# A change to a kernel

A Trainium2 kernel in Tile for eight cores. Each change is traced through the code before it is run; then its result is given, and at the end why.

## The inputs

From the reference program:

~~~python
D_MODEL = 2048
BATCH = 1
SEQ = 512
DEPTH = 1
D_MIX = D_MODEL
D_FOURIER = D_MIX // 2
N_FOURIER_GROUPS = 4
FOURIER_GROUP = D_FOURIER // N_FOURIER_GROUPS
D_MLSTM = D_MIX - D_FOURIER
N_MLSTM_HEADS = 4
HEAD_V = D_MLSTM // N_MLSTM_HEADS
HEAD_QK = HEAD_V // 2
D_QK = N_MLSTM_HEADS * HEAD_QK
N_GATES = 4 * N_MLSTM_HEADS
D_IN = D_FOURIER + 2 * D_QK + 2 * D_MLSTM + N_GATES
CHUNK = 64
D_FF = 5632
CONV_W = 3
N_MOD = 6
EPS = 1e-6
M_INIT = -1e30
kernel_name = "hybrid_fnet_mlstm_convffn_adaln_block"
_drawn_inputs = setup_float32
def setup_float32(seed: int = 0) -> dict:
    key = jax.random.key(0)
    ks = jax.random.split(key, 20)
    f32 = jnp.float32
    H = N_MLSTM_HEADS
    x = jax.random.normal(ks[0], (BATCH, SEQ, D_MODEL), f32)
    c = jax.random.normal(ks[1], (BATCH, D_MODEL), f32)
    w_ada = jax.random.normal(ks[2], (D_MODEL, N_MOD * D_MODEL), f32) * (0.5 * D_MODEL ** -0.5)
    b_ada = 0.02 * jax.random.normal(ks[3], (N_MOD * D_MODEL,), f32)
    norm1_w = 1.0 + 0.02 * jax.random.normal(ks[4], (D_MODEL,), f32)
    w_in = jax.random.normal(ks[5], (D_MODEL, D_IN), f32) * (D_MODEL ** -0.5)
    bi_f = -1.0 + 0.1 * jax.random.normal(ks[6], (H,), f32)
    bf_f = jnp.linspace(3.0, 6.0, H, dtype=f32) + 0.1 * jax.random.normal(ks[7], (H,), f32)
    bi_b = -1.0 + 0.1 * jax.random.normal(ks[8], (H,), f32)
    bf_b = jnp.linspace(3.0, 6.0, H, dtype=f32) + 0.1 * jax.random.normal(ks[9], (H,), f32)
    b_gates = jnp.concatenate([bi_f, bf_f, bi_b, bf_b])
    mlstm_norm_w = 1.0 + 0.02 * jax.random.normal(ks[10], (D_MLSTM,), f32)
    w_out = jax.random.normal(ks[11], (D_MIX, D_MODEL), f32) * (D_MIX ** -0.5)
    norm2_w = 1.0 + 0.02 * jax.random.normal(ks[12], (D_MODEL,), f32)
    w_up = jax.random.normal(ks[13], (D_MODEL, 2 * D_FF), f32) * (D_MODEL ** -0.5)
    w_conv = jax.random.normal(ks[14], (CONV_W, 2 * D_FF), f32) * (CONV_W ** -0.5)
    b_conv = 0.02 * jax.random.normal(ks[15], (2 * D_FF,), f32)
    w_down = jax.random.normal(ks[16], (D_FF, D_MODEL), f32) * (D_FF ** -0.5)
    norm_f_w = 1.0 + 0.02 * jax.random.normal(ks[17], (D_MODEL,), f32)
    return {"x": x, "c": c, "w_ada": w_ada, "b_ada": b_ada, "norm1_w": norm1_w,
            "w_in": w_in, "b_gates": b_gates, "mlstm_norm_w": mlstm_norm_w, "w_out": w_out,
            "norm2_w": norm2_w, "w_up": w_up, "w_conv": w_conv, "b_conv": b_conv,
            "w_down": w_down, "norm_f_w": norm_f_w}
def setup_float32(seed=0):
    import zlib
    import numpy as np
    out = dict(_drawn_inputs(seed))
    spreads = {}
    factors = {'norm1_w': 8.0, 'mlstm_norm_w': 27.951, 'norm2_w': 8.0, 'b_conv': 8.0, 'norm_f_w': 8.182}
    for name, (base, spread) in spreads.items():
        noise = np.random.default_rng([zlib.crc32(name.encode()), seed]).standard_normal(out[name].shape)
        drawn = base * np.exp(spread * noise) if base else spread * noise
        out[name] = __import__('jax').numpy.asarray(drawn.astype(out[name].dtype))
    for name, factor in factors.items():
        out[name] = (out[name] * factor).astype(out[name].dtype)
    return out
def setup_inputs():
    return {k: jnp.asarray(v).astype(jnp.bfloat16) for k, v in setup_float32(0).items()}
~~~

## The kernel

This version passes the check below. Parts that the changes do not touch are left out, as marked.

~~~python
import ml_dtypes
import numpy as np
import concourse.bass as bass
from concourse import mybir
BF = mybir.dt.bfloat16
F32 = mybir.dt.float32
ALU = mybir.AluOpType
ACT = mybir.ActivationFunctionType
GROUPS = [list(range(8))]
AXES = ("core_a", "core_b", "hbm")
EPS = 1e-6
P = 128
# ... lines 13 to 38 left out
def kernel(tc, ins, outs):
# ... lines 40 to 44 left out
    def allgather(dst, src, pat):
        with tc.collective(replica_groups=GROUPS, shared_outs=[dst], sems=1) as cc:
            (recv,) = cc.sems
            inc = cc.remote_dma_broadcast_einops(dst, src, remote_sem=recv, repeat=pat)
            cc.wait_inc(recv, inc, acquire=[dst])
    history = []
    small = []
    def load(out_, in_, depth=3, after=None):
        i = nc.sync.dma_start(out=out_, in_=in_)
        if after is not None:
            tc.add_manual_dep(
                getattr(i, "ins", i),
                after.name,
# ... lines 58 to 60 left out
        if len(history) >= depth:
            tc.add_manual_dep(
                getattr(i, "ins", i),
# ... lines 64 to 67 left out
        history.append(getattr(i, "ins", i))
# ... lines 69 to 71 left out
    def alltoall(dst, src, pat="R P S F -> S P R F"):
        with tc.collective(replica_groups=GROUPS, shared_outs=[dst], sems=1) as cc:
            (recv,) = cc.sems
            inc = cc.remote_dma_broadcast_einops(dst, src, remote_sem=recv, rearrange=pat)
            cc.wait_inc(recv, inc, acquire=[dst])
    ET = mybir.EngineType
    with (
        tc.manual_schedule(engines={ET.PE, ET.SP, ET.Pool, ET.Activation, ET.DVE}),
        tc.sbuf_pool(name="keep", bufs=1) as kp,
        tc.psum_pool(name="pacc", bufs=4) as pacc,
        tc.psum_pool(name="ptp", bufs=2) as ptp,
        tc.psum_pool(name="psm", bufs=2) as psm,
    ):
# ... lines 85 to 87 left out
        pidg = nc.gpsimd.partition_id()
        identb = kp.tile([P, 128], BF, name="identb")
        cst = kp.tile([P, 4, 512], BF, name="cst")
        cgsg = kp.tile([P, 2, 2, 256], BF, name="cgsg")
        ftab = kp.tile([P, 5, 128], F32, name="ftab")
        identf, tri_le, tri_ge = ftab[:, 0, :], ftab[:, 1, :], ftab[:, 2, :]
        ones_f = kp.tile([P, 128], F32, name="ones_f")
        ones_b = kp.tile([P, 128], BF, name="ones_b")
        eps_t = kp.tile([P, 1], F32, name="eps_t")
# ... lines 97 to 102 stand in the diff
        vec2 = kp.tile([P, 4, NCH], F32, name="vec2")
        bg = kp.tile([P, 16], BF, name="bg")
        nfw = kp.tile([P, 256], BF, name="nfw")
        mnw = kp.tile([P, 128], BF, name="mnw")
        modv = kp.tile([P, 12], F32, name="modv")
        sc = kp.tile([P, 16, 2], BF, name="sc")
        scf = kp.tile([P, 16], F32, name="scf")
        wout = kp.tile([P, 16, 256], BF, name="wout")
        wcs = kp.tile([P, 8, 2, 256], BF, name="wcs")
        wup = kp.tile([P, 16, 1472], BF, name="wup")
        xq = kp.tile([P, 2, 8, 260], F32, name="xq")
        xo = kp.tile([P, 4, 256], BF, name="xo")
        xoT = kp.tile([P, 2, 512], BF, name="xoT")
        nc.sync.dma_start(out=identb[:], in_=d_bf[:, 0:128])
        nc.sync.dma_start(out=rt1[0:16, :], in_=ins["c"].rearrange("o (k p) -> (o k) p", p=128))
        nc.scalar.dma_start(
            out=rt1[16:28, :],
            in_=ins["b_ada"].rearrange("(i r q) -> i r q", i=6, r=8)[:, bass.ds(pida, 1), :].rearrange(
# ... lines 121 to 123 left out
        nc.scalar.dma_start(out=rt1[28:44, :], in_=ins["norm1_w"].rearrange("(k p) -> k p", p=128))
        nc.scalar.dma_start(
            out=rt1[44:46, :], in_=ins["norm2_w"][bass.ds(pida * 256, 256)].rearrange("(h p) -> h p", p=128)
        )
        nc.scalar.dma_start(out=bg[:], in_=ins["b_gates"][:].unsqueeze(0).to_broadcast([P, 16]))
        wsrc = ins["w_in"].rearrange("(k p) c -> p k c", p=128)
        with (
            tc.sbuf_pool(name="wada", bufs=2) as wap,
            tc.sbuf_pool(name="ph1", bufs=1) as p1,
        ):
            ada_tiles = {}
            ada_src = ins["w_ada"].rearrange("(k p) c -> p k c", p=128)
            def load_ada(i, n=4, pool=None, after=None):
                t = (pool or wap).tile([P, 16, 256], BF, name="wada")
                s = 16 // n
                for q in range(n):
                    load(
                        t[:, s * q : s * q + s, :],
                        ada_src[:, s * q : s * q + s, bass.ds(pid * 256 + i * 2048, 256)],
                        after=after if q == 0 else None,
                    )
                ada_tiles[i] = t
            def calc_ada(i):
                t = ada_tiles[i]
                ps = psm.tile([P, 2, 2], F32, name="sm")
                for h in range(2):
                    for k in range(16):
                        nc.tensor.matmul(
                            ps[:, h, :],
                            lhsT=(t[k // 8][:, k % 8] if i == 5 else t[:, k])[:, h * 128 : h * 128 + 128],
                            rhs=sc[:, k, :],
                            start=(k == 0),
                            stop=(k == 15),
                        )
                mo = modv[:, 2 * i : 2 * i + 2]
                nc.vector.tensor_add(mo, ps[:, :, 0], vec1[:, 16 + 2 * i : 18 + 2 * i])
                nc.vector.tensor_add(mo, mo, ps[:, :, 1])
            wg = p1.tile([P, 16, 16], BF, name="wg")
            wqk = p1.tile([P, 16, 128], BF, name="wqk")
            wuvo = p1.tile([P, 16, 384], BF, name="wuvo")
            xT = p1.tile([P, 16, 512], BF, name="xT")
            pb = p1.tile([P, 4, 384], BF, name="pb")
            px_cm = tc.sbuf_pool(name="px", bufs=1)
# ... lines 167 to 205 left out
            def load_up(c0, c1, after=None):
                for q in range(4):
                    for v in range(2):
                        load(
                            wup[:, 4 * q : 4 * q + 4, 768 * v + c0 : 768 * v + c1],
                            upsrc[:, 4 * q : 4 * q + 4, bass.ds(pid * FF + v * 5632 + c0, c1 - c0)],
                            after=after if q == 0 and v == 0 else None,
                        )
# ... lines 214 to 221 left out
            g1 = p1.tile([P, 16], F32, name="g1")
# ... lines 223 to 234 left out
            def warm(n, src):
                t = pacc.tile([P, 512], F32, name="acc")
                for _ in range(n):
                    nc.tensor.matmul(t[:], lhsT=identb[:], rhs=src, start=True, stop=True)
            x_tile(0)
            x_tile(1)
            wrm = kp.tile([P, 1], F32, name="wrm")
# ... lines 242 to 266 left out
            pm_cm = tc.sbuf_pool(name="pm", bufs=1, reuse_waits="tile")
            pm_ = pm_cm.__enter__()
# ... lines 269 to 302 left out
            hdv = pidv // 2
# ... lines 304 to 309 left out
                pgs = psm.tile([P, 16], F32, name="sm")
# ... lines 311 to 356 left out
            Dm = [pm_.tile([P, 4, 512], BF, name=f"Dm{d}") for d in range(2)]
            zer = pm_.tile([P, 4], F32, name="zer")
            nc.gpsimd.memset(zer[:], 0.0)
            ex = pm_.tile([P, 2, 4], F32, name="ex")
            def forget_rows():
                nc.vector.scalar_tensor_tensor(
                    out=lf[:], in0=fg[:], scalar=0.0, in1=ea[:], op0=ALU.min, op1=ALU.subtract
                )
                for d in range(2):
                    rev = slice(None) if d == 0 else slice(None, None, -1)
                    nc.vector.tensor_tensor_scan(
                        out=ex[:, d, rev],
                        data0=lf[:, d, rev],
                        data1=zer[:],
                        initial=0.0,
                        op0=ALU.add,
                        op1=ALU.add,
                    )
                nc.vector.tensor_tensor(out=ex[:], in0=ex[:], in1=lf[:], op=ALU.subtract)
            def forget_sums():
                pf = psm.tile([P, 2, 4], F32, name="sm")
                for d, tri in enumerate((tri_le, tri_ge)):
                    nc.tensor.matmul(pf[:, d, :], lhsT=tri, rhs=lf[:, d, :], start=True, stop=False)
                    nc.tensor.matmul(pf[:, d, :], lhsT=ones_f[:], rhs=ex[:, d, :], start=False, stop=True)
                nc.vector.tensor_copy(Fc[:], pf[:])
                for d in range(2):
                    nc.vector.tensor_tensor(out=av[:, d, :], in0=gI[d], in1=Fc[:, d, :], op=ALU.subtract)
            def scan_rows(d):
                pr = ptp.tile([1, 512], F32, name="tp")
                for i in range(4):
                    nc.tensor.transpose(pr[0:1, i * 128 : i * 128 + 128], av[:, d, i : i + 1], identf)
                arow = pm_.tile([1, 512], F32, name="arow")
                nc.scalar.copy(arow[:], pr[:])
# ... lines 390 to 398 left out
            def row_max(d):
                nmb = ptp.tile([P, 512], F32, name="tp")
                nc.tensor.matmul(nmb[:], lhsT=nones[:], rhs=mrow[d][:], start=True, stop=True)
                nmd = pm_.tile([P, 4, 128], F32, name="nmd", bufs=2)
                nmb4 = nmb[:].rearrange("p (i c) -> p i c", i=4)
                nc.vector.tensor_tensor(
                    out=nmd[:], in0=nmb4, in1=ftab[:, 3 + d, :].unsqueeze(1).to_broadcast([P, 4, 128]), op=ALU.add
                )
                for i in range(4):
                    lo, hi = ((i + 1) * 128, 512) if d == 0 else (0, i * 128)
                    if hi > lo:
                        nc.scalar.activation(Dm[d][:, i, lo:hi], nmb[:, lo:hi], ACT.Exp, bias=av[:, d, i : i + 1])
                    nc.scalar.activation(
                        Dm[d][:, i, i * 128 : i * 128 + 128], nmd[:, i, :], ACT.Exp, bias=av[:, d, i : i + 1]
                    )
                return nmb4
            def guard(d, nmb4):
                mdg_ = pm_.tile([P, 512], F32, name="mdg")
                mdg = mdg_[:].rearrange("p (i c) -> p i c", i=4)
                nc.vector.tensor_tensor(out=mdg, in0=nmb4, in1=identf.unsqueeze(1).to_broadcast([P, 4, 128]), op=ALU.mult)
                nc.vector.reduce_sum(emv[:, d, :], mdg, axis=mybir.AxisListType.X)
                nc.vector.tensor_tensor(out=emv[:, d, :], in0=emv[:, d, :], in1=Fc[:, d, :], op=ALU.subtract)
                nc.scalar.activation(emv[:, d, :], emv[:, d, :], ACT.Exp)
            def scale_v(k0, k1):
                for k in range(k0, k1):
# ... lines 424 to 429 stand in the diff
            pq_ = pacc.tile([P, 512], F32, name="acc")
            for k in range(16):
                nc.tensor.matmul(pq_[:], lhsT=qkh[:, k, :], rhs=xT[:, k, :], start=(k == 0), stop=False)
                nc.tensor.matmul(pq_[:], lhsT=qkl[:, k, :], rhs=xT[:, k, :], start=False, stop=(k == 15))
                if k == 5:
                    gates_shift()
                    pg = psm.tile([P, 4, 32], F32, name="sm")
                if 6 <= k < 10:
                    gates_tile(pg, k - 6)
                if k == 9:
                    gates(pg)
                    nc.scalar.activation(ea[:], fg[:], ACT.Abs)
                    nc.scalar.activation(ea[:], ea[:], ACT.Exp, scale=-1.0)
                    nc.scalar.activation(ea[:], ea[:], ACT.Ln, bias=1.0)
                    nc.scalar.activation(wrm[:], eps_t[:], ACT.Exp)
                if k == 12:
                    prx = ptp.tile([P, 512], F32, name="tp")
                    for e in range(2):
                        nc.tensor.matmul(
                            prx[:], lhsT=ones_b[:], rhs=rxd[:, e].rearrange("p i c -> p (i c)"), start=(e == 0), stop=(e == 1)
                        )
                    nc.vector.tensor_copy(rxb[:], prx[:])
                if k == 13:
                    psw = psm.tile([P, 2, 3, 2], F32, name="sm")
                    shift_half(0)
                    psq = psm.tile([P, 2], F32, name="sm")
                    for kk in range(16):
                        nc.tensor.matmul(psq[:], lhsT=wqk[:, kk, :], rhs=shl[:, kk, :], start=(kk == 0), stop=(kk == 15))
# ... lines 458 to 464 stand in the diff
                cs_ = slice(c0, c0 + 256)
                nc.vector.tensor_tensor(out=qf[:, cs_], in0=pq_[:, cs_], in1=rxb[:, cs_], op=ALU.mult)
                nc.scalar.activation(qhl[:, 0, cs_], qf[:, cs_], ACT.Identity, bias=sw[:, 0:1])
            for c0 in (0, 256):
                cs_ = slice(c0, c0 + 256)
                nc.vector.scalar_tensor_tensor(
                    out=qhl[:, 1, cs_], in0=qf[:, cs_], scalar=sw[:, 0:1], in1=qhl[:, 0, cs_], op0=ALU.add, op1=ALU.subtract
                )
            qks = xq[:].rearrange("p n r f -> p (n r f)")[:, 0:4096].bitcast(BF).rearrange("p (r f) -> p r f", r=8)
            allgather(qks, qhl[:].rearrange("p a t -> p (a t)"), "R p f -> S p R f")
            Pm = Dm
            for i in range(4):
                pa = pacc.tile([P, 384], F32, name="acc")
                for k in range(16):
                    nc.tensor.matmul(
                        pa[:], lhsT=xT[:, k, i * 128 : i * 128 + 128], rhs=wuvo[:, k, :], start=(k == 0), stop=(k == 15)
# ... lines 481 to 487 stand in the diff
                        sw2 = p1.tile([P, 2, 3], F32, name="sw2")
                        nc.vector.reduce_sum(sw2[:], psw[:], axis=mybir.AxisListType.X)
                        nc.vector.tensor_tensor(out=sw[:, 1:4], in0=sw2[:, 0, :], in1=sw2[:, 1, :], op=ALU.add)
                        for h in range(2):
                            tp = ptp.tile([P, 512], BF, name="tp")
                            for t in range(4):
                                nc.tensor.transpose(tp[:, t * 128 : t * 128 + 128], xo[:, t, h * 128 : h * 128 + 128], identb[:])
                            nc.scalar.copy(xoT[:, h, :], tp[:])
                        dgbs = []
                        for m in range(3):
# ... lines 498 to 511 stand in the diff
                        nc.tensor.matmul(pbr[:, m * 128 : m * 128 + 128], lhsT=ones_b[:], rhs=dgbs[m][:], start=True, stop=True)
                    nc.scalar.copy(brow[:], pbr[:])
                nc.vector.scalar_tensor_tensor(
                    out=pb[:, i, :], in0=pa[:], scalar=rx[:, i : i + 1], in1=brow[:], op0=ALU.mult, op1=ALU.add
                )
                if i == 0:
# ... lines 518 to 534 stand in the diff
                        for n, (a, b) in enumerate(((0, 0), (0, 1), (1, 0))):
                            nc.tensor.matmul(
                                st[:], lhsT=qk[:, 1, a, t * 128 : t * 128 + 128], rhs=qk[:, 0, b, :], start=(n == 0), stop=(n == 2)
                            )
                        for d in range(2):
                            lo, hi = (t * 128, 512) if d == 0 else (0, (t + 1) * 128)
                            nc.vector.scalar_tensor_tensor(
# ... lines 542 to 545 left out
                                op0=ALU.mult,
                                op1=ALU.mult,
                            )
                    guard(1, n1)
                    sgo = pm_.tile([P, 4, 128], F32, name="nmd", bufs=2)
                    nc.scalar.activation(sgo[:, 0:3], pb[:, 0:3, 256:384], ACT.Tanh, scale=0.5)
# ... lines 552 to 558 stand in the diff
                pw = pool.tile([P, 2, 256], F32, name="tp" if pool is ptp else "acc")
                for a in range(2):
                    for t in range(2):
                        nc.tensor.matmul(
                            pw[:, a, :],
                            lhsT=cgsg[:, a, t, hf * 128 : hf * 128 + 128],
                            rhs=wout[:, 2 * g + t, :],
                            start=(t == 0),
                            stop=(t == 1),
                        )
                folds[r] = pw
            def fold_out(r, engine):
                if engine == "v":
# ... lines 572 to 578 stand in the diff
            def pv_lists(j):
                return ((0, list(range(0, j + 1))), (1, list(range(j, 4))))
            pden = psm.tile([P, 2, 4], F32, name="sm")
            for j in range(4):
                for d, tl in pv_lists(j):
                    for n, i in enumerate(tl):
                        nc.tensor.matmul(
                            pden[:, d, j : j + 1],
                            lhsT=Pm[d][:, i, j * 128 : j * 128 + 128],
                            rhs=ones_b[:, 0:1],
# ... lines 589 to 592 left out
            for j in range(4):
                pv = pacc.tile([P, 2, 128], F32, name="acc")
                for d, tl in pv_lists(j):
                    for n, i in enumerate(tl):
# ... lines 597 to 604 left out
            dn = pm_.tile([P, 2, 4], F32, name="dn")
            nc.vector.scalar_tensor_tensor(out=dn[:], in0=pden[:], scalar=-1.0, in1=emv[:], op0=ALU.mult, op1=ALU.max)
            nc.vector.tensor_tensor(out=dn[:], in0=dn[:], in1=pden[:], op=ALU.max)
            nc.vector.reciprocal(dn[:], dn[:])
            hss = kp.tile([P, 4], F32, name="hss")
            hjk = pm_.tile([P, 128], BF, name="hjk")
            hfa = pm_.tile([P, 4, 128], F32, name="nmd", bufs=2)
            for j in range(4):
                nc.scalar.mul(hfa[:, j, :], pvs[j][:, 0, :], dn[:, 0, j : j + 1])
                nc.vector.scalar_tensor_tensor(
                    out=hfa[:, j, :], in0=pvs[j][:, 1, :], scalar=dn[:, 1, j : j + 1], in1=hfa[:, j, :], op0=ALU.mult, op1=ALU.add
                )
# ... lines 617 to 623 stand in the diff
            fab = kp.tile([P, 512], BF, name="fab")
            fabs = kp.tile([P, 8, 512], BF, name="fabs")
            fold(0)
            for r in range(1, 5):
# ... lines 628 to 639 stand in the diff
            cc_cm = tc.collective(replica_groups=GROUPS, shared_outs=[hsg[:], sh2g[:], fabs[:], hgs[:]], sems=4)
            cc = cc_cm.__enter__()
            def send(n, dst, src):
                inc = cc.remote_dma_broadcast_einops(dst, src, remote_sem=cc.sems[n], repeat="R p f -> S p R f")
                cc.wait_inc(cc.sems[n], inc, acquire=[dst])
            send(0, hsg[:], hss[:])
            send(1, sh2g[:], sh2[:])
            send(2, fabs[:], fab[:])
            fold_out(0, "s")
# ... lines 649 to 661 stand in the diff
                hg = pm_.tile([P, 128], BF, name="hg", bufs=2)
                nc.vector.scalar_tensor_tensor(
                    out=hg[:], in0=hfa[:, j, :], scalar=hr[:, j : j + 1], in1=sgo[:, j, :], op0=ALU.mult, op1=ALU.mult
                )
                nc.tensor.transpose(tph[:, j * 128 : j * 128 + 128], hg[:], identb[:])
# ... lines 667 to 679 stand in the diff
            x1T = p2.tile([P, 2, 512], BF, name="x1T")
            pw_cm = tc.sbuf_pool(name="pw", bufs=1)
            pw = pw_cm.__enter__()
# ... lines 683 to 690 left out
            pbt = psm.tile([P, NCH], F32, name="sm")
# ... lines 692 to 701 left out
            nc.tensor.transpose(tps[:, 0:44], rt2[0:44, :], identb[0:44, 0:44])
            nc.vector.tensor_copy(vec2[:], tps[:, 0:44].rearrange("p (a m) -> p a m", a=4))
            for n in range(2):
# ... lines 705 to 707 left out
                for r in range(8):
                    nc.tensor.matmul(pE[:, 0:257], lhsT=wcs[:, r, 0, ns], rhs=fabs[:, r, 0:257], start=(r == 0), stop=(r == 7))
                for r in range(8):
                    nc.tensor.matmul(pO[:, 0:255], lhsT=wcs[:, r, 1, ns], rhs=fabs[:, r, 257:512], start=(r == 0), stop=(r == 7))
                ev = pw.tile([P, 257], F32, name=f"ev{n}")
                nc.scalar.copy(ev[:], pE[:, 0:257])
                y = pw.tile([P, 512], F32, name=f"y{n}")
                nc.vector.tensor_tensor(out=y[:, 1:256], in0=ev[:, 1:256], in1=pO[:, 0:255], op=ALU.subtract)
                nc.vector.tensor_tensor(out=y[:, 511:256:-1], in0=ev[:, 1:256], in1=pO[:, 0:255], op=ALU.add)
                nc.scalar.copy(y[:, 0:257:256], ev[:, 0:257:256])
                nc.vector.scalar_tensor_tensor(
                    out=y[:], in0=y[:], scalar=modv[:, 4 + n : 5 + n], in1=xoT[:, n, :], op0=ALU.mult, op1=ALU.add
                )
                z_ = pw.tile([P, 512], F32, name=f"yg{n}")
                nc.scalar.mul(z_[:], y[:], g2[:, n : n + 1])
# ... lines 723 to 725 left out
            ssq = p2.tile([P, 4], F32, name="ssq")
            ssg = p2.tile([P, 8, 4], F32, name="ssg")
# ... lines 728 to 733 left out
            with tc.collective(replica_groups=GROUPS, shared_outs=[xgs[0], xgs[1], ssg[:]], sems=3) as cc:
                incs = []
                for n in range(2):
# ... lines 737 to 741 left out
                    nc.vector.scalar_tensor_tensor(
                        out=pay[:], in0=pm1[:], scalar=gg[:, n : n + 1], in1=yg[n][:], op0=ALU.mult, op1=ALU.add
# ... lines 744 to 747 left out
                    nc.vector.scalar_tensor_tensor(
                        out=x1T[:, n, :], in0=pm1[:], scalar=modv[:, 4 + n : 5 + n], in1=yp[n][:], op0=ALU.mult, op1=ALU.add
                    )
# ... lines 751 to 756 stand in the diff
                for i in range(4):
                    for n in range(2):
                        nc.tensor.matmul(
# ... lines 760 to 766 stand in the diff
                cc.wait_inc(cc.sems[2], incs[2], acquire=[ssg[:]])
            pw_cm.__exit__(None, None, None)
            pt_cm = tc.sbuf_pool(name="pt", bufs=1, reuse_waits="tile")
            pt = pt_cm.__enter__()
            act = pt.tile([P, 6, 512], BF, name="act")
            nc.vector.memset(act[0:64, 5, :], 0.0)
            pus = {}
            up_last = [None]
            def up_mm(m, n):
                if m not in pus:
                    pus[m] = pacc.tile([P, 512], F32, name="acc")
                for r in range(8):
                    up_last[0] = nc.tensor.matmul(
                        pus[m][:], lhsT=up_w(2 * r + n, m), rhs=xgs[n][:, r, :], start=(n == 0 and r == 0), stop=(n == 1 and r == 7)
                    )
            first = (0, 6, 1, 7)
            cb = p2.tile([P, NCH], F32, name="cb")
            z = p2.tile([P, NCH, 514], BF, name="z")
            nc.vector.tensor_add(cb[:], vec2[:, 1, :], vec2[:, 2, :])
            nc.vector.tensor_add(cb[:], cb[:], vec2[:, 3, :])
            def conv_consts(ranges):
# ... lines 788 to 790 left out
                            beta(m)
                for a, b in ranges:
                    nc.vector.tensor_tensor(out=cb[:, a:b], in0=cb[:, a:b], in1=pbt[:, a:b], op=ALU.mult)
# ... lines 794 to 801 stand in the diff
                    for q in range(2):
                        load(
                            wdn[:, k, q * 1024 : q * 1024 + 1024],
                            ins["w_down"][k * 128 : k * 128 + 128, q * 1024 : q * 1024 + 1024],
                            after=after if k == 0 and q == 0 else None,
                        )
# ... lines 808 to 818 stand in the diff
            def conv(m):
                t1 = pt.tile([P, 512], F32, name="t1", bufs=2)
                nc.scalar.activation(
                    t1[:], z[:, m, 1:513], ACT.Identity, scale=vec2[:, 2, m : m + 1], bias=cb[:, m : m + 1]
                )
                nc.vector.scalar_tensor_tensor(
                    out=t1[:], in0=z[:, m, 0:512], scalar=vec2[:, 1, m : m + 1], in1=t1[:], op0=ALU.mult, op1=ALU.add
                )
                u = pt.tile([P, 512], BF, name="u", bufs=2)
                nc.vector.scalar_tensor_tensor(
                    out=u[:], in0=z[:, m, 2:514], scalar=vec2[:, 3, m : m + 1], in1=t1[:], op0=ALU.mult, op1=ALU.add
# ... lines 830 to 832 left out
            def finish_tile(m):
                u = conv(m)
                if m < 5:
                    sil[m] = pt.tile([P, 512], BF, name="sa", bufs=2)
                    nc.scalar.activation(sil[m][:], u[:], ACT.Silu)
                elif m == 5:
                    s5 = pt.tile([P, 512], BF, name="sa", bufs=2)
                    nc.scalar.activation(s5[64:128, :], u[0:64, :], ACT.Silu)
                    nc.vector.tensor_tensor(out=act[64:128, 5, :], in0=s5[64:128, :], in1=u[64:128, :], op=ALU.mult)
                else:
                    nc.vector.tensor_tensor(out=act[:, m - 6, :], in0=sil[m - 6][:], in1=u[:], op=ALU.mult)
            for x, m in enumerate(first):
# ... lines 845 to 851 stand in the diff
                    halves = []
                    for q in range(2):
                        t = pt.tile([P, 8, 256], BF, name="stg", bufs=2)
                        for e in range(2):
                            load(
                                t[:, 4 * e : 4 * e + 4, :],
                                ada_src[:, 8 * q + 4 * e : 8 * q + 4 * e + 4, bass.ds(pid * 256 + 5 * 2048, 256)],
# ... lines 859 to 863 left out
                if x > 0:
                    finish_tile(first[x - 1])
            conv_consts(((2, 4), (8, 10)))
            x1t = p2.tile([P, 4, 256], BF, name="x1t")
            for n in range(2):
                tp = ptp.tile([P, 512], BF, name="tp")
                for i in range(4):
# ... lines 871 to 885 stand in the diff
                if m == 5:
# ... lines 887 to 893 stand in the diff
                    prev = None
                unpack(m)
                finish_tile(m)
                if m == 8:
                    nc.scalar.copy(wup[:, :, 704:768], wup[:, :, 768 + 640 : 768 + 704])
# ... lines 899 to 902 left out
            frs = [pt.tile([P, 8, 129], F32, name=f"fr{i}") for i in range(4)]
# ... lines 904 to 907 left out
            def down_mm(i, pd, c, ks, first_, last_):
                for n, k in enumerate(ks):
                    nc.tensor.matmul(
                        pd[:],
                        lhsT=act[:, k, i * 128 : i * 128 + 128],
                        rhs=wdn[:, k, c * 512 : c * 512 + 512],
                        start=(first_ and n == 0),
                        stop=(last_ and n == len(ks) - 1),
# ... lines 916 to 925 stand in the diff
                return rsts[i]
            def reduce(i, rst):
                if i == 3:
                    pq = psm.tile([P, 256], F32, name="sm")
                    for r in range(8):
                        nc.tensor.matmul(pq[:], lhsT=identb[:], rhs=rst[:, r, :], start=(r == 0), stop=(r == 7))
                else:
                    ta = pt.tile([P, 512], F32, name="t1", bufs=2)
                    tb = pt.tile([P, 512], F32, name="t1", bufs=2)
                    for o, r0 in ((ta, 0), (tb, 4)):
                        nc.vector.tensor_tensor(
                            out=o[:].rearrange("p (r c) -> p r c", r=2), in0=rst[:, r0 : r0 + 2], in1=rst[:, r0 + 2 : r0 + 4], op=ALU.add
                        )
                    nc.vector.tensor_tensor(out=ta[:], in0=ta[:], in1=tb[:], op=ALU.add)
                    pq = tb[:, 0:256]
                    nc.vector.tensor_tensor(out=pq, in0=ta[:, 0:256], in1=ta[:, 256:512], op=ALU.add)
                x2 = pt.tile([P, 256], F32, name="x2", bufs=2)
                nc.vector.tensor_tensor(out=x2[:], in0=(pq[:] if i == 3 else pq), in1=g2r[:], op=ALU.mult)
# ... lines 944 to 953 stand in the diff
                cc.wait_inc(cc.sems[4 + i], inc, acquire=[frs[i][:]])
                return frs[i]
            def emit(i, fr):
                rr = pt.tile([P, 1], F32, name="rr", bufs=2)
# ... lines 958 to 970 stand in the diff
                stgs[i] = pt.tile([P, 8, 256], BF, name="stg", bufs=2)
                if i == 0:
                    pds = [pacc.tile([P, 512], F32, name="acc") for c in range(4)]
# ... lines 974 to 976 left out
                        down_mm(i, pds[c], c, (4,), False, True)
                        down_evac(i, pds[c], c)
                else:
# ... lines 980 to 990 stand in the diff
            fp = reduce(3, rst)
            fr = gather(3, fp)
            cc_cm.__exit__(None, None, None)
            emit(3, fr)
            pt_cm.__exit__(None, None, None)
~~~

## The check

Each version is built for the chip and then run in the instruction-level simulator with its race detector on. The run must end, and the outputs must be finite and agree with the reference within bounds. A version can fail by a data race, a semaphore race, a deadlock, NaN or inf, wrong values, a read of memory that it has not written, or a refusal by the build. The simulator fills memory that was never written with NaN and refuses most reads of bytes that still belong to an earlier tile. Tile gives a tile its slot at its first write; tiles of one tag take their slots in the order in which the code first writes them, while other ready work may be reordered; a deadlock over slots is found when the kernel is built. The race detector takes semaphore waits and drains, with what follows from them, as order. Queue order serves between TensorE's matmuls and transposes, except in the row-tile case below; on another engine it does not order a compute instruction's write after an earlier compute instruction's read, whatever the distance. It also counts as data races, when nothing orders them, two engines on one PSUM bank and 32-partition quadrant, reads included; two matmuls from different row tiles of one tiling mode into one bank and quadrant; and two Pool instructions in which different Q7 cores both read or both write the same 16 partitions, the cores being counted from each operand's start partition. A wait on an engine's compute instruction covers its earlier compute instructions. Most reads of SBUF or PSUM bytes last written under another tensor's name are refused, padding included.

## Change 1, to the kernel above

~~~diff
--- before.py
+++ after.py
@@ -97,6 +97,8 @@
         nc.vector.memset(ones_f[:], 1.0)
         nc.vector.memset(ones_b[:], 1.0)
         nc.vector.memset(eps_t[:], EPS)
+        mhalf = kp.tile([P, 4], F32, name="mhalf")
+        nc.vector.memset(mhalf[:], -0.5)
         rt1 = kp.tile([46, 128], BF, name="rt1")
         rt2 = kp.tile([64, 128], BF, name="rt2")
         vec1 = kp.tile([P, 46], F32, name="vec1")
@@ -424,6 +426,11 @@
                     nc.vector.tensor_scalar(
                         out=wuvo[:, k, :], in0=wuvo[:, k, :], scalar1=g1[:, k : k + 1], scalar2=None, op0=ALU.mult
                     )
+            def scale_g(k0, k1):
+                for k in range(k0, k1):
+                    nc.gpsimd.tensor_scalar(
+                        out=wuvo[:, k, :], in0=wuvo[:, k, :], scalar1=g1[:, k : k + 1], scalar2=None, op0=ALU.mult
+                    )
             def scale_s(k0, k1):
                 for k in range(k0, k1):
                     nc.scalar.mul(wuvo[:, k, :], wuvo[:, k, :], g1[:, k : k + 1])
@@ -458,7 +465,8 @@
                     nc.vector.tensor_copy(sw[:, 0:1], psq[:, 0:1])
                     nc.vector.tensor_tensor(out=sw[:, 0:1], in0=sw[:, 0:1], in1=psq[:, 1:2], op=ALU.add)
                     scale_v(0, 5)
-                    scale_s(5, 8)
+                    scale_g(5, 8)
+                    forget_rows()
             qf = p1.tile([P, 512], F32, name="qf")
             qhl = p1.tile([P, 2, 512], BF, name="qhl")
             for c0 in (0, 256):
@@ -481,7 +489,6 @@
                     )
                     if i == 0 and k == 7:
                         shift_half(1)
-                        forget_rows()
                         forget_sums()
                         scale_v(8, 13)
                         scale_s(13, 16)
@@ -498,14 +505,23 @@
                             dgb = p1.tile([P, 128], BF, name=f"dgb{m}")
                             nc.gpsimd.tensor_scalar(out=dgb[:], in0=identb[:], scalar1=sw[:, m + 1 : m + 2], scalar2=None, op0=ALU.mult)
                             dgbs.append(dgb)
-                    if i == 0 and k == 13:
+                    if i == 1 and k == 0:
                         scan_rows(0)
-                    if i == 1 and k == 3:
+                    if i == 1 and k == 6:
                         scan_rows(1)
-                    if i == 1 and k == 12:
+                    if i == 2 and k == 0:
                         n0 = row_max(0)
-                    if i == 2 and k == 5:
+                    if i == 2 and k == 7:
                         n1 = row_max(1)
+                        qk = pm_.tile([P, 2, 2, 512], BF, name="qk")
+                        nc.vector.tensor_copy(
+                            qk[:, 1].rearrange("p b t -> p (b t)"),
+                            qks.rearrange("p (g a) t -> p g a t", a=2)[:, bass.ds(hdv, 1), 1, :].rearrange("p g t -> p (g t)"),
+                        )
+                        nc.vector.tensor_copy(
+                            qk[:, 0].rearrange("p b t -> p (b t)"),
+                            qks.rearrange("p (g a) t -> p g a t", a=2)[:, bass.ds(hdv, 1), 0, :].rearrange("p g t -> p (g t)"),
+                        )
                 if i == 0:
                     pbr = ptp.tile([P, 384], F32, name="tp")
                     for m in range(3):
@@ -518,17 +534,7 @@
                     calc_ada(2)
                     load_up(0, 256)
                     load_ada(4)
-                    load_up(256, 512)
                 if i == 2:
-                    qk = pm_.tile([P, 2, 2, 512], BF, name="qk")
-                    nc.vector.tensor_copy(
-                        qk[:, 1].rearrange("p b t -> p (b t)"),
-                        qks.rearrange("p (g a) t -> p g a t", a=2)[:, bass.ds(hdv, 1), 1, :].rearrange("p g t -> p (g t)"),
-                    )
-                    nc.vector.tensor_copy(
-                        qk[:, 0].rearrange("p b t -> p (b t)"),
-                        qks.rearrange("p (g a) t -> p g a t", a=2)[:, bass.ds(hdv, 1), 0, :].rearrange("p g t -> p (g t)"),
-                    )
                     guard(0, n0)
                     for t in range(4):
                         st = pacc.tile([P, 512], F32, name="acc")
@@ -552,7 +558,6 @@
             sh2 = kp.tile([P, 2], BF, name="sh2")
             sh2g = kp.tile([P, 8, 2], BF, name="sh2g")
             nc.scalar.activation(sgo[:, 3], pb[:, 3, 256:384], ACT.Tanh, scale=0.5)
-            nc.scalar.activation(wrm[:], eps_t[:], ACT.Sqrt)
             folds = {}
             def fold(r, pool=ptp):
                 g, hf = r // 2, r % 2
@@ -572,7 +577,7 @@
                     nc.vector.tensor_copy(wcs[:, r], folds[r][:])
                 else:
                     nc.scalar.copy(wcs[:, r], folds[r][:])
-            nc.gpsimd.tensor_scalar(out=sgo[:], in0=sgo[:], scalar1=0.5, scalar2=0.5, op0=ALU.mult, op1=ALU.add)
+            nc.gpsimd.tensor_scalar(out=sgo[:], in0=sgo[:], scalar1=8.0, scalar2=8.0, op0=ALU.mult, op1=ALU.add)
             nc.gpsimd.tensor_tensor(
                 out=sgo[:], in0=sgo[:], in1=mnw[:].unsqueeze(1).to_broadcast([P, 4, 128]), op=ALU.mult
             )
@@ -617,7 +622,6 @@
             for j in range(4):
                 nc.scalar.activation(hjk[:], hfa[:, j, :], ACT.Square, accum_out=hss[:, j : j + 1])
             calc_ada(3)
-            calc_ada(4)
             pf_ = ptp.tile([P, 512], F32, name="tp")
             for t in range(4):
                 nc.tensor.matmul(pf_[:], lhsT=pb[:, t, 0:128], rhs=cst[:, t, :], start=(t == 0), stop=(t == 3))
@@ -628,12 +632,6 @@
                 fold(r, pacc)
             nc.scalar.copy(fab[:], pf_[:])
             nc.vector.tensor_copy(sh2[:], modv[:, 6:8])
-            g2 = kp.tile([P, 2], F32, name="g2")
-            gg = kp.tile([P, 2], F32, name="gg")
-            nc.vector.scalar_tensor_tensor(
-                out=g2[:], in0=modv[:, 8:10], scalar=1.0, in1=vec1[:, 44:46], op0=ALU.add, op1=ALU.mult
-            )
-            nc.vector.tensor_tensor(out=gg[:], in0=g2[:], in1=modv[:, 4:6], op=ALU.mult)
             hsg = kp.tile([P, 8, 4], F32, name="hsg")
             hsb = kp.tile([P, 512], BF, name="hsb")
             hgs = kp.tile([P, 8, 512], BF, name="hgs")
@@ -649,13 +647,18 @@
             fold_out(1, "v")
             hr = kp.tile([P, 4], F32, name="hr")
             hgv = hsg[:].rearrange("p (g e) i -> p g e i", e=2)
-            nc.vector.tensor_copy(hr[:], hgv[:, bass.ds(hdv, 1), 0, :].rearrange("p g i -> p (g i)"))
-            nc.vector.tensor_tensor(
-                out=hr[:], in0=hr[:], in1=hgv[:, bass.ds(hdv, 1), 1, :].rearrange("p g i -> p (g i)"), op=ALU.add
+            hdg = pidg // 2
+            nc.gpsimd.tensor_tensor(
+                out=hr[:],
+                in0=hgv[:, bass.ds(hdg, 1), 0, :].rearrange("p g i -> p (g i)"),
+                in1=hgv[:, bass.ds(hdg, 1), 1, :].rearrange("p g i -> p (g i)"),
+                op=ALU.add,
             )
-            nc.scalar.activation(hr[:], hr[:], ACT.Sqrt, scale=1.0 / 256, bias=eps_t[:])
-            nc.vector.reciprocal(hr[:], hr[:])
-            for r in (2, 4):
+            nc.gpsimd.tensor_scalar(out=hr[:], in0=hr[:], scalar1=256 * EPS, scalar2=None, op0=ALU.add)
+            nc.gpsimd.tensor_tensor(out=hr[:], in0=hr[:], in1=mhalf[:, 0:4], op=ALU.pow)
+            fold(5)
+            fold(6)
+            for r in (2, 4, 5, 6):
                 fold_out(r, "s")
             tph = psm.tile([P, 512], BF, name="sm")
             for j in range(4):
@@ -667,13 +670,16 @@
             nc.vector.tensor_copy(hsb[:], tph[:])
             send(3, hgs[:], hsb[:])
             cc_cm.__exit__(None, None, None)
-            fold(5)
-            fold(6)
             fold(7, pacc)
+            calc_ada(4)
             fold_out(3, "v")
-            fold_out(5, "s")
-            fold_out(6, "s")
             fold_out(7, "v")
+            g2 = kp.tile([P, 2], F32, name="g2")
+            gg = kp.tile([P, 2], F32, name="gg")
+            nc.vector.scalar_tensor_tensor(
+                out=g2[:], in0=modv[:, 8:10], scalar=1.0, in1=vec1[:, 44:46], op0=ALU.add, op1=ALU.mult
+            )
+            nc.vector.tensor_tensor(out=gg[:], in0=g2[:], in1=modv[:, 4:6], op=ALU.mult)
             pm_cm.__exit__(None, None, None)
         with tc.sbuf_pool(name="ph2", bufs=1, reuse_waits="tile") as p2:
             wdn = p2.tile([P, 6, 2048], BF, name="wdn")
@@ -751,6 +757,7 @@
                     sq = pw.tile([P, 512], BF, name=f"sq{n}")
                     nc.scalar.activation(sq[:], x1T[:, n, :], ACT.Square)
                     sqs.append(sq)
+                warm(3, fabs[:, 0, :])
                 for m in (0, 1, 6, 7):
                     beta(m)
                 pss = psm.tile([P, 4], F32, name="sm")
@@ -760,7 +767,6 @@
                             pss[:, i : i + 1], lhsT=sqs[n][:, i * 128 : i * 128 + 128], rhs=ones_b[:, 0:1], start=(n == 0), stop=(n == 1)
                         )
                 nc.vector.tensor_copy(ssq[:], pss[:])
-                warm(6, fabs[:, 0, :])
                 cc.wait_inc(cc.sems[0], incs[0], acquire=[xgs[0]])
                 incs.append(cc.remote_dma_broadcast_einops(ssg[:], ssq[:], remote_sem=cc.sems[2], repeat="R p f -> S p R f"))
                 cc.wait_inc(cc.sems[1], incs[1], acquire=[xgs[1]])
@@ -794,8 +800,10 @@
                     nc.vector.tensor_add(cb[:, a:b], cb[:, a:b], vec2[:, 0, a:b])
                     nc.scalar.mul(z[:, a:b, 0:514:513], pbt[:, a:b].unsqueeze(2).to_broadcast([P, b - a, 2]), -1.0)
             conv_consts(((0, 2), (6, 8)))
-            for m in first:
+            for x, m in enumerate(first):
                 up_mm(m, 0)
+                if x == 1:
+                    load_up(256, 512, after=getattr(up_last[0], "ins", up_last[0]))
             def load_down(after):
                 nc.gpsimd.memset(wdn[0:64, 5, :], 0.0)
                 for k in range(5):
@@ -808,11 +816,20 @@
                 load(wdn[64:128, 5, :], ins["w_down"][640:704, :])
             r2 = p2.tile([P, 4], F32, name="r2")
             nc.vector.reduce_sum(r2[:], ssg[:].rearrange("p r i -> p i r"), axis=mybir.AxisListType.X)
-            nc.scalar.activation(r2[:], r2[:], ACT.Sqrt, scale=1.0 / 2048, bias=eps_t[:])
-            nc.vector.reciprocal(r2[:], r2[:])
-            dg2 = p2.tile([P, 4, 128], F32, name="dg2")
-            for i in range(4):
-                nc.vector.tensor_scalar(out=dg2[:, i, :], in0=identf, scalar1=r2[:, i : i + 1], scalar2=None, op0=ALU.mult)
+            nc.gpsimd.tensor_scalar(out=r2[:], in0=r2[:], scalar1=2048 * EPS, scalar2=None, op0=ALU.add)
+            nc.gpsimd.tensor_tensor(out=r2[:], in0=r2[:], in1=mhalf[:, 0:4], op=ALU.pow)
+            nc.gpsimd.tensor_scalar(out=r2[:], in0=r2[:], scalar1=2048.0**0.5, scalar2=None, op0=ALU.mult)
+            r2h = p2.tile([P, 2, 4], F32, name="r2h")
+            r2b_ = p2.tile([P, 4], BF, name="r2b_")
+            nc.gpsimd.tensor_copy(r2b_[:], r2[:])
+            nc.gpsimd.tensor_copy(r2h[:, 0], r2b_[:])
+            nc.gpsimd.tensor_tensor(out=r2h[:, 1], in0=r2[:], in1=r2h[:, 0], op=ALU.subtract)
+            dg2 = p2.tile([P, 2, 4, 128], BF, name="dg2")
+            for e in range(2):
+                for i in range(4):
+                    nc.gpsimd.tensor_scalar(
+                        out=dg2[:, e, i, :], in0=identb[:], scalar1=r2h[:, e, i : i + 1], scalar2=None, op0=ALU.mult
+                    )
             r2b = p2.tile([P, 512], F32, name="r2b")
             def unpack(m):
                 nc.vector.tensor_tensor(out=z[:, m, 1:513], in0=pus[m][:], in1=r2b[:], op=ALU.mult)
@@ -845,7 +862,10 @@
                 up_mm(m, 1)
                 if x == 0:
                     prb = ptp.tile([P, 512], F32, name="tp")
-                    nc.tensor.matmul(prb[:], lhsT=ones_f[:], rhs=dg2[:].rearrange("p i c -> p (i c)"), start=True, stop=True)
+                    for e in range(2):
+                        nc.tensor.matmul(
+                            prb[:], lhsT=ones_b[:], rhs=dg2[:, e].rearrange("p i c -> p (i c)"), start=(e == 0), stop=(e == 1)
+                        )
                     nc.scalar.copy(r2b[:], prb[:])
                     arrived = getattr(up_last[0], "ins", up_last[0])
                     load_up(512, 704, after=arrived)
@@ -871,15 +891,10 @@
                     nc.tensor.transpose(tp[:, i * 128 : i * 128 + 128], x1T[:, n, i * 128 : i * 128 + 128], identb[:])
                 nc.scalar.copy(x1t[:, :, n * 128 : n * 128 + 128], tp[:].rearrange("p (i c) -> p i c", i=4))
             g2r = p2.tile([P, 256], F32, name="g2r")
+            pgr = None
             def gate2_row():
-                calc_ada(5)
-                pgr = psm.tile([P, 256], F32, name="sm")
                 for h in range(2):
-                    dg = p2.tile([P, 128], F32, name=f"dg{h}")
-                    nc.vector.tensor_scalar(
-                        out=dg[:], in0=identf, scalar1=modv[:, 10 + h : 11 + h], scalar2=None, op0=ALU.mult
-                    )
-                    nc.tensor.matmul(pgr[:, h * 128 : h * 128 + 128], lhsT=ones_f[:], rhs=dg[:], start=True, stop=True)
+                    nc.tensor.matmul(pgr[:, h * 128 : h * 128 + 128], lhsT=ones_f[:], rhs=dg[h][:], start=True, stop=True)
                 nc.scalar.copy(g2r[:], pgr[:])
             prev = first[3]
             for m in (2, 8, 3, 9, 5, 4, 10):
@@ -887,7 +902,15 @@
                     conv_consts(((4, 6), (10, 11)))
                 up_mm(m, 0)
                 up_mm(m, 1)
+                if m == 5:
+                    calc_ada(5)
+                    dg = [p2.tile([P, 128], F32, name=f"dg{h}") for h in range(2)]
+                    for h in range(2):
+                        nc.vector.tensor_scalar(
+                            out=dg[h][:], in0=identf, scalar1=modv[:, 10 + h : 11 + h], scalar2=None, op0=ALU.mult
+                        )
                 if m == 4:
+                    pgr = psm.tile([P, 256], F32, name="sm")
                     gate2_row()
                 if prev is not None:
                     finish_tile(prev)
@@ -916,10 +939,11 @@
                     )
             def down_evac(i, pd, c):
                 dst = stgs[i][:, 2 * c : 2 * c + 2, :].rearrange("p s c -> p (s c)")
-                if c != 3:
+                if i == 3 and c == 3:
+                    nc.vector.tensor_copy(dst[:, 0:256], pd[:, 0:256])
+                    nc.scalar.copy(dst[:, 256:512], pd[:, 256:512])
+                else:
                     nc.scalar.copy(dst, pd[:])
-                else:
-                    nc.vector.tensor_copy(dst, pd[:])
             def exchange(i):
                 inc = cc.remote_dma_broadcast_einops(rsts[i], stgs[i][:], remote_sem=cc.sems[i], rearrange="R P S F -> S P R F")
                 cc.wait_inc(cc.sems[i], inc, acquire=[rsts[i]])
@@ -944,10 +968,8 @@
                 nc.vector.tensor_tensor(out=x2[:], in0=x2[:], in1=x1t[:, i, :], op=ALU.add)
                 fp = pt.tile([P, 129], F32, name="fp", bufs=2)
                 jk = pt.tile([P, 256], BF, name="jk")
-                fss = pt.tile([P, 1], F32, name="fss", bufs=2)
-                nc.scalar.activation(jk[:], x2[:], ACT.Square, accum_out=fss[:])
+                nc.scalar.activation(jk[:], x2[:], ACT.Square, accum_out=fp[:, 128:129])
                 nc.vector.tensor_tensor(out=fp[:, 0:128].bitcast(BF), in0=x2[:], in1=nfw[:], op=ALU.mult)
-                nc.vector.tensor_copy(fp[:, 128:129], fss[:])
                 return fp
             def gather(i, fp):
                 inc = cc.remote_dma_broadcast_einops(frs[i][:], fp[:], remote_sem=cc.sems[4 + i], repeat="R p f -> S p R f")
@@ -958,13 +980,42 @@
                 nc.vector.reduce_sum(
                     rr[:], fr[:, :, 128:129].rearrange("p r o -> p (r o)"), axis=mybir.AxisListType.X
                 )
-                nc.scalar.activation(rr[:], rr[:], ACT.Sqrt, scale=1.0 / 2048, bias=eps_t[:])
-                nc.vector.reciprocal(rr[:], rr[:])
+                nc.gpsimd.tensor_scalar(out=rr[:], in0=rr[:], scalar1=2048 * EPS, scalar2=None, op0=ALU.add)
+                nc.gpsimd.tensor_tensor(out=rr[:], in0=rr[:], in1=mhalf[:, 0:1], op=ALU.pow)
                 ot = pt.tile([P, 8, 256], BF, name="ot", bufs=2)
-                nc.vector.tensor_scalar(out=ot[:], in0=fr[:, :, 0:128].bitcast(BF), scalar1=rr[:], scalar2=None, op0=ALU.mult)
-                nc.sync.dma_start(
-                    out=out[0, i * 128 : i * 128 + 128, :], in_=ot[:].rearrange("p r c -> p (r c)")
-                )
+                if i == 3:
+                    nc.vector.tensor_scalar(
+                        out=ot[:, 0:5],
+                        in0=fr[:, 0:5, 0:128].bitcast(BF),
+                        scalar1=rr[:],
+                        scalar2=2048.0**0.5,
+                        op0=ALU.mult,
+                        op1=ALU.mult,
+                    )
+                    nc.sync.dma_start(
+                        out=out[0, i * 128 : i * 128 + 128, 0:1280], in_=ot[:, 0:5].rearrange("p r c -> p (r c)")
+                    )
+                    nc.vector.tensor_scalar(
+                        out=ot[:, 5:8],
+                        in0=fr[:, 5:8, 0:128].bitcast(BF),
+                        scalar1=rr[:],
+                        scalar2=2048.0**0.5,
+                        op0=ALU.mult,
+                        op1=ALU.mult,
+                    )
+                    nc.scalar.dma_start(
+                        out=out[0, i * 128 : i * 128 + 128, 1280:2048], in_=ot[:, 5:8].rearrange("p r c -> p (r c)")
+                    )
+                else:
+                    nc.vector.tensor_scalar(
+                        out=ot[:],
+                        in0=fr[:, :, 0:128].bitcast(BF),
+                        scalar1=rr[:],
+                        scalar2=2048.0**0.5,
+                        op0=ALU.mult,
+                        op1=ALU.mult,
+                    )
+                    nc.sync.dma_start(out=out[0, i * 128 : i * 128 + 128, :], in_=ot[:].rearrange("p r c -> p (r c)"))
             early = (0, 1, 2, 3, 5)
             rst = fr = None
             for i in range(4):
@@ -980,11 +1031,14 @@
                     for c in range(4):
                         pd = pacc.tile([P, 512], F32, name="acc")
                         down_mm(i, pd, c, early + (4,), True, True)
-                        if c == 1:
+                        if c == 3:
                             fp = reduce(i - 1, rst)
-                            fr = gather(i - 1, fp)
                         down_evac(i, pd, c)
+                if 0 < i < 3:
+                    fr = gather(i - 1, fp)
                 rst = exchange(i)
+                if i == 3:
+                    fr = gather(i - 1, fp)
                 if i > 0:
                     emit(i - 1, fr)
             warm(8, fabs[:, 0, :])
~~~

### Trace

1. The diff in order.
- `mhalf` [128,4] F32 in `kp`, memset to -0.5 on DVE.
- `scale_g` is defined; slices 5..7 of `wuvo` go from ACT to Pool. `forget_rows` moves into the `pq_` loop, k == 13.
- `scan_rows` moves to i=1 (k=0, 6), `row_max` to i=2 (k=0, 7), and the `qk` copies to i=2, k=7.
- `load_up(256, 512)` leaves phase 1. The Sqrt warm-up goes. `sgo` scale 0.5 becomes 8.0.
- `calc_ada(4)`, `g2` and `gg` move behind `send(3)`; `fold(5)` and `fold(6)` move before it.
- `hr` is made on Pool with `pow`.
- `warm(6)` becomes an earlier `warm(3)`. `load_up(256, 512, after=...)` is issued at x == 1.
- `r2`, `r2h` and a bf16 `dg2` pair are made on Pool; `prb` becomes two bf16 matmuls.
- `calc_ada(5)` and `dg` move to m == 5, `pgr` to m == 4.
- `down_evac` is split for i=3, c=3. `accum_out` goes straight into `fp`. `emit` uses `pow` and splits i=3. `reduce` and `gather` shift.

2. Scale factors. `hr` = (s + 256·EPS)^-0.5 = (1/16)·(s/256 + EPS)^-0.5. `sgo` = 8·tanh + 8 = 16·(0.5·tanh + 0.5). The factor 16 cancels in `hg`. For `r2`, (s + 2048·EPS)^-0.5 times 2048^0.5 equals the old reciprocal root. `emit` applies the same factor through `scalar2=2048.0**0.5`, in all three `nc.vector.tensor_scalar` calls. Bases are sums of squares plus a positive constant, so `pow` gives no NaN.

3. Are the Pool operands legal? `hr`, `hsg`, `mhalf`, `r2`, `r2b_`, `r2h`, `dg2`, `identb`, `wuvo`, `g1` and `rr` are all SBUF tiles; none is PSUM. Every one starts at partition 0, so core k serves the same 16 partitions in each instruction. The Trainium skill does not list ALU operations per engine, so `pow` in a Pool `tensor_tensor` is a residual doubt; shapes agree: [128,4] with `mhalf[:, 0:4]`, [128,1] with `mhalf[:, 0:1]`. `hdg = pidg // 2` uses the partition id already read on `nc.gpsimd`.

4. `wuvo` coverage: `scale_v(0, 5)`, `scale_g(5, 8)`, `scale_v(8, 13)`, `scale_s(13, 16)` cover 0..15 once each. Reads by the `pa` matmuls come after in program order, and Tile adds the cross-engine waits.

5. `forget_rows` reads `fg` and `ea`. `ea` is finished at k == 9 by the `ACT.Ln` line, and `zer` is memset earlier. Its results `lf` and `ex` are read by `forget_sums` at i=0, k=7, still later. Where `lf` is created is left out.

6. ptp has two slots. First writes run `prx`, two `tp` for `xoT`, `pbr`, `pr`(0), `pr`(1), `nmb`(0), `nmb`(1). `pbr` now precedes `pr`(0); its reader `nc.scalar.copy(brow[:], pbr[:])` is issued at i=0, ahead of i=1. `pr`(0) and `pr`(1) are read inside `scan_rows`. The two `nmb` tiles are held until `guard(0, n0)` and `guard(1, n1)` at the end of i=2; no ptp tile is shown being written between. No slot cycle arises.

7. `qk` copies at k=7 of i=2 make DVE wait for the allgather of `qhl`. Could this stall in a ring? `qhl` is complete before i=0 and each core sends before that wait. PE keeps going into `pa` meanwhile. The `st` matmuls read `qk` afterwards.

8. Fold slots. ptp: `pf_`, fold 0, fold 5, fold 6. `pf_` is read by `nc.scalar.copy(fab[:], pf_[:])` and fold 0 by `fold_out(0, "s")`, both issued before `fold(5)`. pacc: the four `pv`, folds 1..4, then fold 7, which needs one released; `fold_out(1, "v")` and the outs of 2 and 4 come earlier. Outs across the code: 0, 1, 2, 4, 5, 6, 3, 7; all eight `wcs` rows are written.

9. psm has two slots: `pden`, ada 3, `tph`, ada 4, `pbt`, `pss`, ada 5, `pgr`. `tph` follows the `dn` reads of `pden`; ada 4 follows the DVE adds of ada 3; `pbt` follows the copy into `hsb`. `pbt` lasts to `conv_consts(((4, 6), (10, 11)))` at m == 5, which stands before `calc_ada(5)`; ada 5 can use the slot of `pss`, copied long before. `pgr` then finds a free slot.

10. `calc_ada(4)` reads the `wada` tile loaded by `load_ada(4)`; no later load of that tag is printed, ada 5 using `stg`. `g2` reads `modv[:, 8:10]` after it, and `gg` reads `modv[:, 4:6]` from `calc_ada(2)`. Their uses (`g2[:, n : n + 1]`, `gg`) lie in phase 2, later in order. `sh2` needs only 6:8.

11. Deferred weights. `load_up(256, 512)` fills columns 256..511 and 1024..1279 of `wup`, that is tiles m = 2, 3, 8, 9. First users are the betas of `conv_consts(((2, 4), (8, 10)))` and `up_mm(2, 0)`, after the first loop; `first` is 0, 6, 1, 7. SP holds on `up_mm(6, 0)`, an earlier PE instruction needing only columns loaded before, so no cycle. Whether line 788 skips other betas is left out, but its call with (0..1, 6..7) concerns loaded columns.

12. `warm(3, ...)` takes a pacc slot before `pss`; the tile has no reader and frees after its three matmuls. The four `pus` tiles come later.

13. `dg2` [128,2,4,128] bf16 is 2048 bytes per partition, as the F32 form was. `prb` sums high and residual parts with `start=(e == 0)`, about 16 mantissa bits; `ones_b` and `dg2` are both bf16. The small additions in bytes are `mhalf`, `r2h` and `r2b_`, while `fss` with two slots goes.

14. `gate2_row` reads `pgr` and `dg`, both bound in the enclosing function, `dg` at m == 5 before m == 4 in (2, 8, 3, 9, 5, 4, 10). `modv[:, 10:12]` is fresh from `calc_ada(5)`.

15. The sharpest spot: `nc.vector.tensor_copy(dst[:, 0:256], pd[:, 0:256])` and `nc.scalar.copy(dst[:, 256:512], pd[:, 256:512])` read one PSUM bank from two engines. The Trainium skill says such reads collide even at disjoint columns. Is there an order? Tile tracks dependencies by bank and serialises two engines on one bank of one tensor; `row_max` likewise gives `nmb` to DVE and ACT. Ordered.

16. `fp` column 128 is written by ACT and columns 0:128 by DVE, disjoint bytes; `gather` reads the whole afterwards. `fp` has two slots, so `fp`(2) waits for the source read of gather 0, tracked on the tile.

17. Tail order on Pool, i=1: gather(0), exchange(1), emit(0); i=3: exchange(3), gather(2), emit(2); then gather(3), emit(3). `reduce(i - 1, rst)` at c == 3 uses the prior exchange's `rst` before `rst = exchange(i)`. Each gather is sent before its own `rr` needs it, and each semaphore 0..7 serves one transfer. All cores run the same order, so no wait rests on a later send.

18. `emit(3)`: `ot[:, 0:5]` is 1280 columns and `ot[:, 5:8]` is 768, with DRAM ranges 0:1280 and 1280:2048. The whole row is written.

19. No fault was found. The riskiest new access is the two-engine read of `pd`, closed by the bank-level ordering; behind it stands `pow` on Pool, where legality is not stated. The forecast is that the version passes.

Verdict before the run: it passes the check (chance of passing: 80 in 100).

### Result

The version passed the check.

## Why change 1 passed

A near version was refused by the build:

~~~text
AssertionError: tensor_scalar on nc.gpsimd: op0=add and op1=pow must each be one of bypass, add, subtract, mult, max, min, is_equal, is_gt, is_ge, is_le, is_lt, the Pool engine's TENSOR_SCALAR op set (neuron-cc: NCC_IXCG966 "Instruction engine check failed (Pool)"; a bit-vector op pair is a Vector-engine-only form there, NCC_IBIR766). not_equal and the bit-vector ops run on nc.vector.tensor_scalar; divide, pow, mod and abs_max on neither engine's tensor_scalar
~~~

From that version to this one:

~~~diff
--- before.py
+++ after.py
@@ -98,4 +98,6 @@
         nc.vector.memset(ones_b[:], 1.0)
         nc.vector.memset(eps_t[:], EPS)
+        mhalf = kp.tile([P, 4], F32, name="mhalf")
+        nc.vector.memset(mhalf[:], -0.5)
         rt1 = kp.tile([46, 128], BF, name="rt1")
         rt2 = kp.tile([64, 128], BF, name="rt2")
@@ -653,5 +655,6 @@
                 op=ALU.add,
             )
-            nc.gpsimd.tensor_scalar(out=hr[:], in0=hr[:], scalar1=256 * EPS, scalar2=-0.5, op0=ALU.add, op1=ALU.pow)
+            nc.gpsimd.tensor_scalar(out=hr[:], in0=hr[:], scalar1=256 * EPS, scalar2=None, op0=ALU.add)
+            nc.gpsimd.tensor_tensor(out=hr[:], in0=hr[:], in1=mhalf[:, 0:4], op=ALU.pow)
             fold(5)
             fold(6)
@@ -814,5 +817,6 @@
             r2 = p2.tile([P, 4], F32, name="r2")
             nc.vector.reduce_sum(r2[:], ssg[:].rearrange("p r i -> p i r"), axis=mybir.AxisListType.X)
-            nc.gpsimd.tensor_scalar(out=r2[:], in0=r2[:], scalar1=2048 * EPS, scalar2=-0.5, op0=ALU.add, op1=ALU.pow)
+            nc.gpsimd.tensor_scalar(out=r2[:], in0=r2[:], scalar1=2048 * EPS, scalar2=None, op0=ALU.add)
+            nc.gpsimd.tensor_tensor(out=r2[:], in0=r2[:], in1=mhalf[:, 0:4], op=ALU.pow)
             nc.gpsimd.tensor_scalar(out=r2[:], in0=r2[:], scalar1=2048.0**0.5, scalar2=None, op0=ALU.mult)
             r2h = p2.tile([P, 2, 4], F32, name="r2h")
@@ -977,5 +981,6 @@
                     rr[:], fr[:, :, 128:129].rearrange("p r o -> p (r o)"), axis=mybir.AxisListType.X
                 )
-                nc.gpsimd.tensor_scalar(out=rr[:], in0=rr[:], scalar1=2048 * EPS, scalar2=-0.5, op0=ALU.add, op1=ALU.pow)
+                nc.gpsimd.tensor_scalar(out=rr[:], in0=rr[:], scalar1=2048 * EPS, scalar2=None, op0=ALU.add)
+                nc.gpsimd.tensor_tensor(out=rr[:], in0=rr[:], in1=mhalf[:, 0:1], op=ALU.pow)
                 ot = pt.tile([P, 8, 256], BF, name="ot", bufs=2)
                 if i == 3:
~~~

The change could most easily have broken at the inverse square roots on Pool. The near version fused them, `scalar2=-0.5, op0=ALU.add, op1=ALU.pow`, in one `nc.gpsimd.tensor_scalar` each for `hr`, `r2` and `rr`. The build refused it. The deciding rule comes from the message: both operations of a Pool `tensor_scalar` must be in a listed set, which has `add` and `mult` but no `pow`, and `pow` is on neither engine's `tensor_scalar`. The message names the operation pair but not the tile; any of the three calls breaks the rule.

Here each call is split: `tensor_scalar` with `op0=ALU.add` and `scalar2=None`, then `nc.gpsimd.tensor_tensor(..., op=ALU.pow)`. The build accepted that form, so the list does not bind `tensor_tensor`.

The exponent must then be a tensor. `nc.vector.memset(mhalf[:], -0.5)` writes all four columns of `mhalf` before any read. The tile lies in `keep`, which stays open throughout, and is sliced `0:4` for `hr` and `r2` and `0:1` for `rr`. The values agree: `hr` is 1/16 of the old reciprocal root, met by 8.0 in place of 0.5 on `sgo`; `r2` and `emit` multiply by `2048.0**0.5`.

A chip run: not run.

The trace in hindsight. The forecast was right. Steps 2 and 3 decided it: the scale factors cancel, and the operands of the new Pool instructions are SBUF tiles of matching shape. 

The result settles step 3's doubt, "`pow` in a Pool `tensor_tensor`", for build and simulator. Step 3 did not separate the two instruction forms, though the message and this pass together show that the form decides legality; step 19 ranked `pow` behind the two-engine read of `pd`. That read, ordered in step 15 by bank tracking, also passed the race detector.

Step 5 left the creation of `lf` open, and step 11 a condition on the betas, both in left-out lines.

To carry over. When a root moves to Pool as a power, check the operation against that instruction form's own set: `pow` was refused in `tensor_scalar` and accepted in `tensor_tensor`. Then check that the exponent tile is written before its first read and matches in shape.
